# A change to a kernel

A Trainium2 kernel in Tile. Each change is traced through the code before it is run; then its result is given, and at the end why.

## The inputs

From the reference program:

~~~python
D_MODEL = 1024
BATCH = 1
SEQ = 512
DEPTH = 2
N_MEM = 256
BLOCK_Q = 128
MIX_WIDTH = D_MODEL
MEM_WIDTH = D_MODEL // 4
MAIN_WIDTH = MIX_WIDTH - MEM_WIDTH
MEM_HEADS = 4
MEM_DIM = MEM_WIDTH // MEM_HEADS
MLA_V = 64
MLA_HEADS = MAIN_WIDTH // MLA_V
MLA_NOPE = 64
MLA_ROPE = 32
MLA_QK = MLA_NOPE + MLA_ROPE
Q_LORA = 384
KV_LORA = 256
ROPE_THETA = 10000.0
MAX_POS_OFFSET = 4096
FOX_DIM = 64
FOX_HEADS = MAIN_WIDTH // FOX_DIM
EPS = 1e-6
N_A = (DEPTH + 1) // 2
N_B = DEPTH // 2
A_IN = Q_LORA + KV_LORA + MLA_ROPE + MEM_WIDTH + MIX_WIDTH
B_IN = 3 * MAIN_WIDTH + FOX_HEADS + MEM_WIDTH + MIX_WIDTH
CHUNK = 64
HGRN_BLOCK = 16
SB_BLOCK = 128
N_EVEN = (DEPTH + 1) // 2
N_ODD = DEPTH // 2
A_HEADS = 4
A_DK = 128
A_DV = 128
A_QK = A_HEADS * A_DK
A_V = A_HEADS * A_DV
B_HEADS = 4
B_HD = 128
B_WIDTH = B_HEADS * B_HD
P_EVEN = 2 * A_QK + 2 * A_V + 3 * B_WIDTH
MIX_EVEN = A_V + B_WIDTH
C_HEADS = 8
C_DQK = 64
C_DV = 128
C_QK = C_HEADS * C_DQK
C_V = C_HEADS * C_DV
def setup_inputs(seed=0):
    out = dict(first_inputs(seed))
    for name, value in second_inputs(seed + 1).items():
        if name != "x":
            out[name + "_2"] = value
    return out
def setup_inputs(seed=0):
    import zlib
    import numpy as np
    out = dict(_drawn_inputs(seed))
    spreads = {}
    factors = {'norm_pre': 2.839,
     'norm_post': 4.898,
     'mem_norm': 8.0,
     'q_norm_a': 6.825,
     'kv_norm_a': 4.431,
     'ada_b_2': 2.892,
     'norm_mix_g_2': 8.0,
     'norm_ffn_g_2': 8.0,
     'hgrn_norm_g_2': 8.0,
     'odd_conv_b_2': 64.0,
     'odd_norm_g_2': 64.0,
     'ffn_conv_b_2': 21.402,
     'final_g_2': 8.195,
     'odd_conv_w_2': 5.505}
    for name, (base, spread) in spreads.items():
        noise = np.random.default_rng([zlib.crc32(name.encode()), seed]).standard_normal(out[name].shape)
        drawn = base * np.exp(spread * noise) if base else spread * noise
        out[name] = jnp.asarray(drawn.astype(out[name].dtype))
    for name, factor in factors.items():
        out[name] = (out[name] * factor).astype(out[name].dtype)
    return out
~~~

## The kernel

This version passes the check below. Parts that the changes do not touch are left out, as marked.

~~~python
from contextlib import ExitStack
import numpy as np
import concourse.bass as bass
import concourse.tile as tile
from concourse import mybir
F32 = mybir.dt.float32
F32R = mybir.dt.float32r
BF16 = mybir.dt.bfloat16
I32 = mybir.dt.int32
U8 = mybir.dt.uint8
AF = mybir.ActivationFunctionType
ALU = mybir.AluOpType
AX = mybir.AxisListType
PSUM = bass.MemoryType.PSUM
S = 512
D = 1024
# ... lines 17 to 22 stand in the diff
    out = np.zeros((w.shape[0], len(idx)), w.dtype)
    at = idx >= 0
    out[:, at] = w[:, idx[at]]
    return out
UNIT = 1024
def _units(kt, c, by_token):
    if kt * c <= UNIT:
        return [(0, kt, 0, c)]
# ... lines 31 to 34 left out
def _chunk(w, by_token=False):
    k, c = w.shape
    w = w.reshape(k // 128, 128, c).transpose(1, 0, 2)
    return np.concatenate([np.ascontiguousarray(w[:, k0:k1, c0:c1]).ravel()
                           for k0, k1, c0, c1 in _units(k // 128, c, by_token)])
# ... lines 40 to 87 left out
SQ4 = [_r(256 * i, 256 * i + 256) for i in range(4)]
# ... lines 89 to 93 left out
    def add(name, a):
        VOFF[name] = (sum(p.shape[1] for p in parts), a.shape[1])
        parts.append(a.astype(a.dtype))
# ... lines 97 to 151 left out
def _pack(i):
# ... lines 153 to 170 left out
    put("w_even_out", f("even_w_out_2")[0], SQ4)
    put("w_odd", f("odd_w_in_2")[0], _plan_odd(), (1, 4, 7, 10))
    put("w_odd_out", f("odd_w_out_2")[0], SQ4)
    for l in range(2):
        put(f"w_fin{l}", f("ffn_w_in_2")[l], _plan_ffn_in())
        w = f("ffn_w_out_2")[l]
        a[f"w_fout{l}"] = np.concatenate(
# ... lines 178 to 195 stand in the diff
        self.sm = P("sm", 4)
        self.fillers, self.late = [], 1000
        self.ps_acc = P("ps_acc", 2, space=PSUM)
        self.ps_sc = P("ps_sc", 2, space=PSUM)
        self.ps_tr = P("ps_tr", 2, space=PSUM)
        self.ps_o = P("ps_o", 2, space=PSUM)
    def q(self, dt=F32):
        return self.quad.tile([128, 4, S], dt, name="quad", tag="quad")
    def pairs(self):
        while True:
            t = self.q(F32R)
            yield t[:, 0], t[:, 1]
            yield t[:, 2], t[:, 3]
    def p2(self, dt=F32):
        return self.ph.tile([128, S], dt, name="ph", tag="ph")
    def h(self, dt=F32):
        return self.hd.tile([128, S], dt, name="hd", tag="hd")
    def tm(self, dt=F32):
        return self.tmp.tile([128, S], dt, name="tmp", tag="tmp")
    def s(self, n):
        return self.sm.tile([128, n], F32, name="sm", tag=f"sm{n}")
    def acc(self):
        return self.ps_acc.tile([128, S], F32, name="acc", tag="acc")
    def v(self, name, k=None):
        o, n = VOFF[name]
        return self.vecs[:, o:o + n] if k is None else self.vecs[:, o + k:o + k + 1]
    def fill(self, n=1):
        for _ in range(n):
            if self.fillers:
                with self.tc.high_priority(offset=-self.late):
                    self.fillers.pop(0)()
    def act_set(self, name):
        self.tc.keep_in_program_order(self.nc.scalar.preload_act_table_set(name))
    def split(self, src, out):
        hi, lo = out
        self.nc.scalar.copy(hi, src)
        self.nc.vector.tensor_tensor(lo, src, hi.bitcast(F32), op=ALU.subtract)
        return hi, lo
    def weights(self, name, off, kt, c, by_token=False):
        nc = self.nc
        units = _units(kt, c, by_token)
        got = {}
        def load(u):
            k0, k1, c0, c1 = units[u]
            kn, cn = k1 - k0, c1 - c0
            o = off + sum(128 * (b - a) * (e - d) for a, b, d, e in units[:u])
            view = lambda t: t[:, :kn * cn].rearrange("p (k c) -> p k c", c=cn)
            st = self.wst.tile([128, UNIT], F32, name="wst", tag="wst")
            d = self.ap[name]
            nc.sync.dma_start(st[:, :kn * cn], bass.AP(tensor=d.tensor, offset=d.offset + o,
                                                       ap=[[kn * cn, 128], [1, kn * cn]]))
            hi = self.whl.tile([128, UNIT], F32R, name="whi", tag="whi")
            lo = self.whl.tile([128, UNIT], F32R, name="wlo", tag="wlo")
            nc.scalar.copy(hi[:, :kn * cn], st[:, :kn * cn])
            nc.vector.tensor_tensor(lo[:, :kn * cn], st[:, :kn * cn], hi[:, :kn * cn].bitcast(F32), op=ALU.subtract)
            return view(hi), view(lo)
        def get(k, c0, n):
            for u, (k0, k1, a, b) in enumerate(units):
                if k0 <= k < k1 and a <= c0 < b:
                    if u not in got:
                        got[u] = load(u)
                    hi, lo = got[u]
                    return hi[:, k - k0, c0 - a:c0 - a + n], lo[:, k - k0, c0 - a:c0 - a + n]
        return get, c
    def mm3(self, out, lh, ll, rh, rl, start, stop):
        mm = self.nc.tensor.matmul
        mm(out, lh, rh, start=start, stop=False)
        mm(out, lh, rl, start=False, stop=False)
        mm(out, ll, rh, start=False, stop=stop)
    def chunks(self, name, plan, kt):
        off = 0
        for c in plan:
# ... lines 268 to 305 stand in the diff
        nc.vector.tensor_reduce(nm, ps[:, :n], axis=AX.X, op=ALU.max, negate=True)
        P = self.tmp.tile([128, S], F32, name="P", tag="tmp")[:, :n]
        sm = self.s(1)
        nc.scalar.activation(P, ps[:, :n], AF.Exp, bias=nm, accum_out=sm)
        rs = self.s(1)
        nc.vector.reciprocal(rs, sm)
        nc.vector.tensor_scalar(P, P, rs, None, op0=ALU.mult)
        tr = self.ps_tr.tile([128, S], F32, name="tr", tag="tr")
# ... lines 314 to 327 left out
            ps = self.ps_sc.tile([128, S], F32, name="sc", tag="sc")
# ... lines 329 to 345 left out
        Y[j] = self.split(gate, next(self.ynew))
# ... lines 347 to 354 left out
                    ps = self.ps_sc.tile([128, S], F32, name="sc", tag="sc")
# ... lines 356 to 361 left out
    def setup(self):
        nc, cst, ap = self.nc, self.cst, self.ap
# ... lines 364 to 385 left out
        self.negones = cst.tile([128, 128], F32, name="negones")
        nc.vector.memset(self.negones, -1.0)
        self.one = cst.tile([128, 1], F32, name="one")
# ... lines 389 to 391 left out
        self.mod = []
        self.km, self.vm = [], []
    def rope_tables(self):
# ... lines 395 to 397 left out
        nc.scalar.dma_start(pi_, bass.AP(tensor=p.tensor, offset=p.offset, ap=[[0, 128], [1, S]]))
# ... lines 399 to 406 left out
        for i in range(2):
            m, ph, phn = (self.rope_c[:, c:c + 1] for c in (2 * i, 2 * i + 1, 4 + i))
# ... lines 409 to 416 left out
            nc.vector.tensor_scalar(ang, ang, ph, float(np.float32(3.1415925)), op0=ALU.add, op1=ALU.min)
            nc.vector.tensor_scalar(ang, ang, float(np.float32(-3.1415925)), None, op0=ALU.max)
            t = self.p2()
            nc.scalar.activation(t, ang, AF.Sin)
            out.append(t)
        self.rope = out
    def mem_kv(self):
# ... lines 424 to 430 stand in the diff
            hi, lo = mh[:, k], ml[:, k]
# ... lines 432 to 444 stand in the diff
        vm = self.cst.tile([128, 2, 256], F32, name=f"vm{l}")
        self.km.append(km)
        self.vm.append(vm)
        def ev_k(i, ps):
            nc.vector.tensor_tensor(km[:, i], ps, self.rm, op=ALU.mult)
        def ev_v(i, ps):
            nc.scalar.activation(vm[:, i], ps, AF.Copy, scale=self.rmT[:, i:i + 1])
        self.gemm_t(self.weights(f"w_mem{l}", 0, KT, 256), self.M, ev_k, n=256)
        self.gemm_n(self.weights(f"w_mem{l}", KT * 128 * 256, KT, 256, True), self.M, ev_v, nt=2)
    def modulations(self):
        nc = self.nc
        self.cs = self.cst.tile([128, KT], F32, name="cs")
        nc.scalar.activation(self.cs, self.v("c"), AF.Silu)
        ps = self.ps_o.tile([128, S], F32, name="adaps", tag="o")
# ... lines 459 to 498 stand in the diff
            self.nc.vector.scalar_tensor_tensor(o, ps, scale, self.r, op0=ALU.mult, op1=ALU.mult)
            return o
        return ev
    def gates(self, name, offs, X):
        G = [self.q(), self.q()]
        G = [G[k // 4][:, k % 4] for k in range(KT)]
        for n, o in enumerate(offs):
            def ev(i, ps):
                g = G[2 * n + i]
# ... lines 508 to 537 stand in the diff
        nc.vector.tensor_tensor(self.r2, self.r, self.r, op=ALU.mult)
        offs = [o for o, _ in self.chunks("w_in0", _plan_in0(), KT)]
        W = lambda i: self.weights("w_in0", offs[i], KT, 256)
        new = self.pairs()
        CQ, CK = [], []
        ssq, ssk = self.sumsq(), self.sumsq()
        def low(dst, ss, gain):
            def ev(ps):
                g = self.v(gain, len(dst))
                hi, lo = next(new)
                nc.scalar.activation(hi, ps, AF.Copy, scale=g)
                nc.vector.scalar_tensor_tensor(lo, ps, g, hi.bitcast(F32), op0=ALU.mult, op1=ALU.subtract)
                ss.add(ps)
                dst.append((hi, lo))
# ... lines 552 to 567 left out
        qm = []
        evm = self.scaled(0.125)
        self.gemm_t(W(3), X, lambda i, ps: qm.append(evm(ps)))
        eq = self.low_rank(ssq.total(), "q_norm", 384)
        fq = self.tm()
        nc.vector.scalar_tensor_tensor(fq, eq, 96.0 ** -0.5, self.r, op0=ALU.mult, op1=ALU.mult)
        FQ = [self.p2() for e in range(2)]
# ... lines 575 to 577 left out
            nc.vector.tensor_copy(FQ[e][b:b + 64], fq[b:b + 64])
        ek = self.low_rank(ssk.total(), "kv_norm", 256)
# ... lines 580 to 586 stand in the diff
                nc.scalar.activation(V[i][:, 384 * g:384 * g + 384], ps, AF.Copy, scale=fkT[:, i:i + 1])
            self.gemm_n(self.weights("w_vup", o, 2, c, True), CK, ev_v)
        G = self.gates("w_in0", offs[4:], X)
        Y, self.ynew = [None] * KT, self.pairs()
        self.act_set(LN_EXP)
        self.mem_attention(0, qm, G, Y)
        oq = [o for o, _ in self.chunks("w_qup", _plan_qup(), 3)]
        ok = [o for o, _ in self.chunks("w_kup", _plan_kup(), 2)]
        for j in range(6):
            Q = []
            def ev_q(i, ps):
                q = self.h()
                nc.vector.tensor_tensor(q, ps, FQ[i], op=ALU.mult)
                Q.append(q)
            kb = KB[j % 2]
            def ev_k(i, ps):
                nc.vector.tensor_tensor(kb[0:64, 0], ps[0:64], fk[0:64], op=ALU.mult)
                nc.vector.tensor_tensor(kb[64:128, 1], ps[64:128], fk[64:128], op=ALU.mult)
            self.gemm_t(self.weights("w_qup", oq[j], 3, 256), CQ, ev_q)
            self.gemm_t(self.weights("w_kup", ok[j], 2, 128), CK, ev_k)
# ... lines 607 to 614 stand in the diff
    def log_sigmoid(self, z, out):
        nc = self.nc
        nc.scalar.activation(out, z, AF.Abs)
# ... lines 618 to 631 stand in the diff
            z, l, F, o = self.tm(), self.tm(), self.tm(), self.tm()
            nc.vector.tensor_tensor(z, ps, self.r, op=ALU.mult)
# ... lines 634 to 637 left out
            for dst, a in ((LF, 0), (RF, 64)):
                nc.vector.memset(dst[64 - a:128 - a].bitcast(F32), -1.0 if a == 0 else 1.0)
                hi = self.tm(F32R)
                nc.vector.tensor_copy(hi[a:a + 64], F[a:a + 64])
                nc.vector.tensor_copy(dst[a:a + 32], hi[a:a + 32].bitcast(F32))
# ... lines 643 to 656 stand in the diff
        self.mem_attention(1, qm, G, Y)
        evk = self.scaled(1.0)
        for j in range(6):
            QK = []
            self.gemm_t(W(9 + j), X, lambda i, ps: QK.append((evm if i == 0 else evk)(ps)))
            PTs = []
            for e in range(2):
                lf = self.h(F32R)
                nc.vector.tensor_scalar(lf, LF.bitcast(F32), self.hot[:, 2 * j + e:2 * j + e + 1], None, op0=ALU.mult)
                r = slice(64 * e, 64 * e + 64)
# ... lines 667 to 704 stand in the diff
        junk = self.tm()
        i = 0
        for ps in ps_list:
            for u in range(ps.shape[1]):
                nc.scalar.activation(junk[:, 128 * i:128 * i + 128], ps[:, u, :128], AF.Square, accum_out=ss[:, i:i + 1])
                i += 1
        if rd is not None:
            nc.vector.tensor_tensor(ss, ss, rd, op=ALU.mult)
# ... lines 713 to 715 left out
        nc.gpsimd.tensor_tensor(c, ss, self.mhalf, op=ALU.pow)
        if rd is not None:
            nc.vector.tensor_tensor(c, c, rd, op=ALU.mult)
        on = self.tm().rearrange("p (i d) -> p i d", d=128)
        i = 0
        for ps in ps_list:
# ... lines 722 to 724 left out
            i += u
        tr = self.ps_tr.tile([128, S], F32, name="tr", tag="tr")
# ... lines 727 to 733 stand in the diff
        lb, om = self.cst.tile([128, 4], F32, name="lb"), self.cst.tile([128, 4], F32, name="om")
        z = self.v("lb")
        e, c = self.s(4), self.s(4)
        nc.vector.tensor_tensor(e, z, z, op=ALU.subtract)
        nc.scalar.activation(e, e, AF.Exp)
        nc.vector.reciprocal(c, e)
# ... lines 740 to 746 stand in the diff
        Y, self.ynew = [None] * KT, self.pairs()
# ... lines 748 to 760 stand in the diff
                def ev(i, ps):
                    if i == 0:
                        nc.scalar.activation(f, ps, AF.Sigmoid)
                        nc.scalar.activation(k, ps, AF.Sigmoid, scale=-1.0)
                        nc.vector.tensor_scalar(f, f, om[:, h:h + 1], lb[:, h:h + 1], op0=ALU.mult, op1=ALU.add)
                        nc.vector.tensor_scalar(k, k, om[:, h:h + 1], None, op0=ALU.mult)
                    else:
                        nc.scalar.copy(q, ps)
                        nc.vector.tensor_tensor(qf, ps, f, op=ALU.mult)
# ... lines 770 to 772 left out
        for p in range(2):
            V = self.vp.tile([128, 2, 768], F32, name="V", tag="V").rearrange("p a b -> p (a b)")
            V = V[:, :1024].rearrange("p (a b) -> p a b", b=256)
            self.gemm_n(W(8 + 3 * p), X, lambda i, ps: nc.scalar.copy(V[:, i], ps))
            for u in range(2):
                h = 2 * p + u
                q, k = (self.h() for _ in range(2))
                def ev(i, ps):
                    if i == 0:
                        nc.scalar.activation(q, ps, AF.Copy, scale=128.0 ** -0.5)
                    else:
# ... lines 784 to 790 stand in the diff
        Sd, So = St[:, :512].rearrange("p (j t) -> p j t", t=128), St[:, 512:1280]
        nc.gpsimd.memset(Sd, 0.0)
        tot = f
        for l in range(-1, 9):
            a = q if l < 0 else qf
            if l >= 1:
# ... lines 797 to 803 left out
                if l < 8:
                    nt = self.tm()[:, :nb]
                    nc.vector.tensor_tensor(nt, tv[:, :, 0], tv[:, :, 1], op=ALU.mult)
                    tot = nt
            ps = self.ps_sc.tile([128, S], F32, name="sc", tag="sc")
# ... lines 809 to 825 left out
        off = {0: 0, 1: 384, 2: 640}
# ... lines 827 to 831 left out
        tr = self.head_norm([po], None)
        yt = self.tm()
        nc.vector.scalar_tensor_tensor(yt, tr, self.v("hgrn_g", h), gate, op0=ALU.mult, op1=ALU.mult)
        Y[h] = self.split(yt, next(self.ynew))
    def stick_head(self, h, q, k, V, Y):
# ... lines 837 to 840 left out
        for j in reversed(range(4)):
            a = 128 * j
            d = slice(a, a + 128)
            ps = self.ps_sc.tile([128, S], F32, name="sc", tag="sc")
# ... lines 845 to 851 left out
            for m in range(3, j, -1):
                nc.tensor.matmul(ps[:, 128 * m:], self.negones, L[:, m, 128 * m:], start=False, stop=False,
# ... lines 854 to 857 left out
        for j in range(4):
            nc.tensor.matmul(po[:, 128 * j:], V[:, j], A[:, j, 128 * j:], start=j == 0, stop=j == 3)
# ... lines 860 to 868 stand in the diff
        g = slice(32, 40)
        a = self.p2()
        M = self.p2()
        aT = self.cst.tile([128, 4, 8], F32, name="aT")
        en = self.cst.tile([128, 4, 8], F32, name="en")
        nhot = self.cst.tile([128, 8], F32, name="nhot")
        nc.vector.tensor_scalar(nhot, self.hot[:, 0:8], -1.0, None, op0=ALU.mult)
        def ev_gate(i, ps):
# ... lines 877 to 885 left out
            nc.vector.tensor_tensor(a[g], ig[g], F[g], op=ALU.subtract)
# ... lines 887 to 889 left out
            for t in range(4):
                for u, w in ((0, a), (1, F)):
# ... lines 892 to 898 stand in the diff
            V = V[:, :1032].rearrange("p (a u b) -> p a u b", u=2, b=129)
# ... lines 900 to 906 stand in the diff
                nc.scalar.activation(o, ps, AF.Sigmoid)
                O.append(o)
            def ev_qk(i, ps):
                c = p + 4 * i
                y = self.h()
                nc.scalar.activation(y, ps, AF.Identity, bias=self.v("ocb", c), scale=self.v("ocw3", c))
                for s in range(1, 4):
                    nc.vector.scalar_tensor_tensor(y[:, s:], ps[:, :S - s], self.v(f"ocw{3 - s}", c), y[:, s:],
# ... lines 915 to 926 stand in the diff
        pm = self.ps_tr.tile([128, S], F32, name="tr", tag="tr")
        nc.tensor.matmul(pm, nhot[g, h:h + 1].to_broadcast([8, 128]), M[g], start=True, stop=True)
        E = self.tm()
# ... lines 930 to 935 left out
            ps = self.ps_sc.tile([128, S], F32, name="sc", tag="sc")
# ... lines 937 to 943 left out
        for u in range(2):
            po = self.ps_sc.tile([128, 2, 129], F32, name="sc", tag="sc")
            for i in range(2):
                tt = 2 * u + i
                for j in range(tt + 1):
                    nc.tensor.matmul(po[:, i], Wt[:, j, 128 * tt:128 * tt + 128], V[:, j], start=j == 0, stop=j == tt)
            nc.scalar.activation(dd[:, 2 * u:2 * u + 2], po[:, :, 128], AF.Abs)
            pieces.append(po)
        nc.vector.tensor_tensor(dd, dd, en[:, :, h], op=ALU.max)
        rd = self.s(4)
        nc.vector.reciprocal(rd, dd)
        tr = self.head_norm(pieces, None, rd)
# ... lines 956 to 1009 stand in the diff
    e.rope_tables()
    e.modulations()
    e.act_set(LN_EXP)
# ... lines 1013 to 1023 stand in the diff
    import concourse.bacc as bacc
# ... lines 1025 to 1027 left out
    ap["out"] = nc.dram_tensor("out_0_dram", (128, KT, S), F32, kind="ExternalOutput").ap()
# ... lines 1029 to 1038 left out
~~~

## The check

Each version is built for the chip and then run in the instruction-level simulator with its race detector on. The run must end, and the outputs must be finite and agree with the reference within bounds. A version can fail by a data race, a semaphore race, a deadlock, NaN or inf, wrong values, a read of memory that it has not written, or a refusal by the build. The simulator fills memory that was never written with NaN and refuses most reads of bytes that still belong to an earlier tile. Tile gives a tile its slot at its first write; tiles of one tag take their slots in the order in which the code first writes them, while other ready work may be reordered; a deadlock over slots is found when the kernel is built.

## Change 1, to the kernel above

~~~diff
--- before.py
+++ after.py
@@ -17,6 +17,8 @@
 KT = D // 128
 EPS = 1e-6
 NEG = -1e30
+FULL = slice(0, S)
+HALVES = (slice(0, 256), slice(256, 512))
 LN_EXP = "natural_log_exp_and_others"
 def _cols(w, idx):
     idx = np.asarray(idx)
@@ -178,18 +180,18 @@
             [_chunk(w[128 * g0:128 * g1, 256 * n:256 * n + 256]) for g0, g1 in FFN_GROUPS for n in range(4)])
         w = f("ada_w_2")[l]
         a[f"w_ada{l}"] = np.concatenate(
-            [_chunk(w[128 * k:128 * k + 128, 512 * n:512 * n + 512]) for n in range(12) for k in range(KT)])
+            [_chunk(w[256 * k:256 * k + 256, 256 * n:256 * n + 256]) for n in range(24) for k in range(KT // 2)])
     return a
 class _Emit:
     def __init__(self, ctx, tc, ap):
         self.tc, self.nc, self.ap = tc, tc.nc, ap
         P = lambda name, bufs, **k: ctx.enter_context(tc.tile_pool(name=name, bufs=bufs, **k))
         self.cst = P("cst", 1)
-        self.wst = P("wst", 3)
-        self.whl = P("whl", 3)
+        self.wst = P("wst", 2)
+        self.whl = P("whl", 4)
         self.quad = P("quad", 11)
-        self.ph = P("ph", 6)
-        self.hd = P("hd", 6)
+        self.ph = P("ph", 5)
+        self.hd = P("hd", 5)
         self.vp = P("vp", 2)
         self.adap = P("adap", 1)
         self.tmp = P("tmp", 4)
@@ -268,38 +270,76 @@
             c = c if isinstance(c, int) else len(c)
             yield off, c
             off += kt * 128 * c
+    def tile_t(self, ps, get, c0, X, sp=FULL):
+        kt = len(X)
+        for k, (xh, xl) in enumerate(X):
+            wh, wl = get(k, c0, 128)
+            self.mm3(ps, wh, wl, xh[:, sp], xl[:, sp], k == 0, k == kt - 1)
+    def tile_n(self, ps, get, c, X, i):
+        kt = len(X)
+        t = slice(128 * i, 128 * i + 128)
+        for k, (xh, xl) in enumerate(X):
+            wh, wl = get(k, 0, c)
+            self.mm3(ps, xh[:, t], xl[:, t], wh, wl, k == 0, k == kt - 1)
     def gemm_t(self, w, X, evac, n=S):
         get, c = w
-        kt = len(X)
         for i in range(c // 128):
             ps = self.acc()
-            for k, (xh, xl) in enumerate(X):
-                wh, wl = get(k, 128 * i, 128)
-                self.mm3(ps[:, :n], wh, wl, xh[:, :n], xl[:, :n], k == 0, k == kt - 1)
+            self.tile_t(ps[:, :n], get, 128 * i, X, slice(0, n))
             evac(i, ps[:, :n])
     def gemm_n(self, w, X, evac, nt=4):
         get, c = w
-        kt = len(X)
         for i in range(nt):
             ps = self.acc()
-            for k, (xh, xl) in enumerate(X):
-                t = slice(128 * i, 128 * i + 128)
-                wh, wl = get(k, 0, c)
-                self.mm3(ps[:, :c], xh[:, t], xl[:, t], wh, wl, k == 0, k == kt - 1)
+            self.tile_n(ps[:, :c], get, c, X, i)
             evac(i, ps[:, :c])
-    def sumsq(self, n=S):
-        return _SumSq(self, n)
+    def gemm_first(self, X, n, ts):
+        tiles = []
+        for u, ((get, c), evac) in enumerate(ts):
+            for i in range(2):
+                if n is None and u == 0:
+                    ps = self.acc()
+                else:
+                    ps = self.ps_sc.tile([128, S], F32, name="sc", tag="sc")
+                tiles.append((ps, get, i, evac))
+        for h, sp in enumerate(HALVES):
+            if n is not None:
+                (get, c), evac = n
+                for i in (2 * h, 2 * h + 1):
+                    ps = self.acc()
+                    self.tile_n(ps[:, :c], get, c, X, i)
+                    evac(i, ps[:, :c])
+            for ps, get, i, evac in tiles:
+                self.tile_t(ps[:, sp], get, 128 * i, X, sp)
+        for ps, get, i, evac in tiles:
+            evac(i, ps)
+    def gemm_last(self, name, off, kt, X, evac, after):
+        W = lambda i: self.weights(name, off + i * kt * 128 * 128, kt, 128)[0]
+        last = 3
+        for i in range(KT - last):
+            ps = self.acc()
+            self.tile_t(ps, W(i), 0, X)
+            evac(i, ps, FULL)
+        ws = {i: W(i) for i in range(KT - last, KT)}
+        for sp in HALVES:
+            for i in ws:
+                ps = self.acc()
+                self.tile_t(ps[:, :256], ws[i], 0, X, sp)
+                evac(i, ps[:, :256], sp)
+            after(sp)
+    def sumsq(self, pe=False):
+        return _SumSq(self, pe)
     def rstd(self, ss, dim, n=S, out=None):
         r = out if out is not None else self.tm()[:, :n]
         self.nc.scalar.activation(r, ss, AF.Ln, bias=self.eps, scale=-1.0 / dim)
         self.nc.scalar.activation(r, r, AF.Exp, scale=-0.5)
         return r
-    def columns(self, row, nt, out):
+    def columns(self, row, tiles, out):
         ps = self.ps_o.tile([128, S], F32, name="colps", tag="o")
-        for i in range(nt):
+        for i in tiles:
             self.nc.tensor.matmul(ps[:, i:i + 1], row[0:1, 128 * i:128 * i + 128], self.one[0:1],
                                   start=True, stop=True)
-        self.nc.vector.tensor_copy(out, ps[:, :nt])
+        self.nc.vector.tensor_copy(out[:, tiles[0]:tiles[-1] + 1], ps[:, tiles[0]:tiles[-1] + 1])
     def softmax_pt(self, PT, tt, ps, n):
         nc = self.nc
         nm = self.s(1)
@@ -424,7 +464,7 @@
         nc, n = self.nc, 256
         mt = self.q().rearrange("p q t -> p (q t)").rearrange("p (k t) -> p k t", t=n)
         nc.sync.dma_start(mt, self.ap["memT"])
-        ss = self.sumsq(n)
+        ss = self.sumsq()
         M = []
         mh, ml = (self.q(F32R).rearrange("p q t -> p (q t)").rearrange("p (k t) -> p k t", t=n) for _ in range(2))
         for k in range(KT):
@@ -432,13 +472,13 @@
             g = self.v("mem_norm", k)
             nc.scalar.activation(hi, mt[:, k], AF.Copy, scale=g)
             nc.vector.scalar_tensor_tensor(lo, mt[:, k], g, hi.bitcast(F32), op0=ALU.mult, op1=ALU.subtract)
-            ss.add(mt[:, k])
+            ss.add(mt[:, k], slice(0, n))
             M.append((hi, lo))
         self.M = M
-        self.rm = self.cst.tile([128, n], F32, name="rm")
-        self.rstd(ss.total(), D, n, self.rm)
+        self.rm = self.h()[:, :n]
+        self.rstd(ss.total(slice(0, n)), D, n, self.rm)
         self.rmT = self.cst.tile([128, 2], F32, name="rmT")
-        self.columns(self.rm, 2, self.rmT)
+        self.columns(self.rm, range(2), self.rmT)
     def mem_layer(self, l):
         nc = self.nc
         km = self.cst.tile([128, 2, 256], F32, name=f"km{l}")
@@ -459,40 +499,33 @@
         for l in range(2):
             m = self.cst.tile([128, 48], F32, name=f"mod{l}")
             self.mod.append(m)
-            for n in range(12):
+            for n in range(24):
                 self.fillers.append(lambda l=l, n=n: self.ada(l, n, ps[:, 64 * l:64 * l + 48]))
             self.fillers.append(lambda l=l, m=m: nc.vector.tensor_tensor(
                 m, ps[:, 64 * l:64 * l + 48], self.v(f"ada_b{l}"), op=ALU.add))
     def ada(self, l, n, ps):
         nc = self.nc
-        acc = self.adap.tile([128, S], F32, name="ada_acc", tag="ada_acc")
+        acc = self.adap.tile([128, 256], F32, name="ada_acc", tag="ada_acc")
+        d = self.ap[f"w_ada{l}"]
         for k in range(KT):
-            st = self.adap.tile([128, S], F32, name="ada_st", tag="ada_st", bufs=2)
-            d = self.ap[f"w_ada{l}"]
-            nc.sync.dma_start(st, bass.AP(tensor=d.tensor, offset=d.offset + (KT * n + k) * 128 * S,
-                                            ap=[[S, 128], [1, S]]))
-            c = self.cs[:, k:k + 1]
+            if k % 2 == 0:
+                st = self.adap.tile([128, 2, 256], F32, name="ada_st", tag="ada_st", bufs=2)
+                nc.sync.dma_start(st.rearrange("p k c -> p (k c)"),
+                                  bass.AP(tensor=d.tensor, offset=d.offset + (KT * n + k) * 128 * 256,
+                                          ap=[[512, 128], [1, 512]]))
+            c, w = self.cs[:, k:k + 1], st[:, k % 2]
             if k == 0:
-                nc.vector.tensor_scalar(acc, st, c, None, op0=ALU.mult)
+                nc.vector.tensor_scalar(acc, w, c, None, op0=ALU.mult)
             else:
-                nc.vector.scalar_tensor_tensor(acc, st, c, acc, op0=ALU.mult, op1=ALU.add)
-        for i in range(4):
-            nc.tensor.matmul(ps[:, 4 * n + i:4 * n + i + 1], acc[:, 128 * i:128 * i + 128], self.one, start=True, stop=True)
+                nc.vector.scalar_tensor_tensor(acc, w, c, acc, op0=ALU.mult, op1=ALU.add)
+        for i in range(2):
+            nc.tensor.matmul(ps[:, 2 * n + i:2 * n + i + 1], acc[:, 128 * i:128 * i + 128], self.one, start=True, stop=True)
     def pre_norm(self, l):
-        nc = self.nc
-        ss = self.sumsq()
-        X = []
-        new = self.pairs()
+        n = _PreNorm(self, l)
         for k in range(KT):
-            g = self.v(f"norm_pre{l}", k)
-            hi, lo = next(new)
-            nc.scalar.activation(hi, self.x[:, k], AF.Copy, scale=g)
-            nc.vector.scalar_tensor_tensor(lo, self.x[:, k], g, hi.bitcast(F32), op0=ALU.mult, op1=ALU.subtract)
-            ss.add(self.x[:, k])
-            X.append((hi, lo))
-        self.r = self.p2()
-        self.rstd(ss.total(), D, S, self.r)
-        return X
+            n.add(k, FULL)
+        n.run(FULL)
+        return n.X
     def scaled(self, scale=1.0):
         def ev(ps):
             o = self.h()
@@ -508,30 +541,32 @@
                 self.nc.vector.tensor_tensor(g, ps, self.r, op=ALU.mult)
                 self.nc.scalar.activation(g, g, AF.Silu)
             self.gemm_t(self.weights(name, o, KT, 256), X, ev)
-            self.fill()
+            self.fill(2)
         return G
-    def out_first(self, l, Y):
+    def out_first(self, l, Y, nxt):
         nc = self.nc
         ss = self.sumsq()
         R = [self.q(), self.q()]
         R = [R[k // 4][:, k % 4] for k in range(KT)]
-        for n, (o, c) in enumerate(self.chunks(f"w_out{l}", SQ4, KT)):
-            def ev(i, ps):
-                nc.scalar.copy(R[2 * n + i], ps)
-                ss.add(ps)
-            self.gemm_t(self.weights(f"w_out{l}", o, KT, 256), Y, ev)
-        r = self.rstd(ss.total(), D)
-        for k in range(KT):
-            nc.vector.tensor_tensor(R[k], R[k], r, op=ALU.mult)
-            nc.vector.scalar_tensor_tensor(self.x[:, k], R[k], self.v(f"norm_post{l}", k), self.x[:, k],
-                                           op0=ALU.mult, op1=ALU.add)
+        def ev(i, ps, sp):
+            nc.scalar.activation(R[i][:, sp], ps, AF.Copy, scale=self.v(f"norm_post{l}", i))
+            ss.add(ps, sp)
+        def after(sp):
+            r = self.rstd(ss.total(sp), D, 256)
+            for k in range(KT):
+                e = nc.gpsimd if k % 2 else nc.vector
+                e.tensor_tensor(R[k][:, sp], R[k][:, sp], r, op=ALU.mult)
+                nc.vector.tensor_tensor(self.x[:, k, sp], R[k][:, sp], self.x[:, k, sp], op=ALU.add)
+                nxt.add(k, sp)
+            nxt.run(sp)
+        self.gemm_last(f"w_out{l}", 0, KT, Y, ev, after)
     def low_rank(self, ss, gains, dim):
         nc = self.nc
         f = self.tm()
         nc.vector.tensor_tensor(f, ss, self.r2, op=ALU.mult)
         self.rstd(f, dim, S, f)
         return f
-    def block_a(self):
+    def block_a(self, nxt):
         nc = self.nc
         X = self.pre_norm(0)
         self.r2 = self.p2()
@@ -580,7 +615,7 @@
         fk = self.p2()
         nc.vector.tensor_tensor(fk, ek, self.r, op=ALU.mult)
         fkT = self.cst.tile([128, 4], F32, name="fkT")
-        self.columns(fk, 4, fkT)
+        self.columns(fk, range(4), fkT)
         V = self.values()
         for g, (o, c) in enumerate(self.chunks("w_vup", _plan_vup(), 2)):
             def ev_v(i, ps):
@@ -607,8 +642,8 @@
             PTs = [self.causal_scores(Q[e], kb[:, e]) for e in range(2)]
             po = self.pv_pair(PTs, [V[s][:, 128 * j:128 * j + 128] for s in range(4)], 4)
             self.gated(po, G[j], Y, j)
-            self.fill()
-        self.out_first(0, Y)
+            self.fill(2)
+        self.out_first(0, Y, nxt)
     def values(self):
         t = [self.vp.tile([128, 2, 768], F32, name="V", tag="V") for _ in range(2)]
         return [t[i // 2][:, i % 2] for i in range(4)]
@@ -618,14 +653,22 @@
         nc.scalar.activation(out, out, AF.Exp, scale=-1.0)
         nc.scalar.activation(out, out, AF.Ln, bias=self.one[:out.shape[0]] if out.shape[0] == 128 else 1.0)
         nc.vector.scalar_tensor_tensor(out, z, 0.0, out, op0=ALU.min, op1=ALU.subtract)
-    def block_b(self):
-        nc = self.nc
-        X = self.pre_norm(1)
+    def block_b(self, pre, nxt):
+        nc = self.nc
+        X = pre.X
         plan = _plan_in1()
         offs = [o for o, _ in self.chunks("w_in1", plan, KT)]
         W = lambda i: self.weights("w_in1", offs[i], KT, len(plan[i]), i in (1, 2, 3))
-        rT = self.cst.tile([128, 4], F32, name="rT")
-        self.columns(self.r, 4, rT)
+        V = self.values()
+        def ev_v(g):
+            def ev(i, ps):
+                nc.scalar.activation(V[i][:, 256 * g:256 * g + 256], ps, AF.Copy, scale=pre.rT[:, i:i + 1])
+            return ev
+        qm = []
+        evm = self.scaled(0.125)
+        self.gemm_first(X, (W(1), ev_v(0)), [(W(4), lambda i, ps: qm.append(evm(ps)))])
+        self.gemm_n(W(2), X, ev_v(1))
+        self.gemm_n(W(3), X, ev_v(2))
         LF = self.p2(F32R)
         RF = self.p2(F32R)
         def ev_f(i, ps):
@@ -643,14 +686,6 @@
                 nc.vector.tensor_tensor(dst[a + 32:a + 64], F[a + 32:a + 64], hi[a + 32:a + 64].bitcast(F32),
                                         op=ALU.subtract)
         self.gemm_t(W(0), X, ev_f)
-        V = self.values()
-        for g in range(3):
-            def ev_v(i, ps):
-                nc.scalar.activation(V[i][:, 256 * g:256 * g + 256], ps, AF.Copy, scale=rT[:, i:i + 1])
-            self.gemm_n(W(1 + g), X, ev_v)
-        qm = []
-        evm = self.scaled(0.125)
-        self.gemm_t(W(4), X, lambda i, ps: qm.append(evm(ps)))
         G = self.gates("w_in1", offs[5:9], X)
         Y, self.ynew = [None] * KT, self.pairs()
         self.act_set(LN_EXP)
@@ -667,38 +702,21 @@
                 PTs.append(self.causal_scores(QK[0][r], QK[1][r], (lf, RF)))
             po = self.pv_pair(PTs, [V[s][:, 128 * j:128 * j + 128] for s in range(4)], 4)
             self.gated(po, G[j], Y, j)
-            self.fill()
-        self.out_first(1, Y)
-    def modulate(self, l, which):
-        nc = self.nc
-        g = self.v(f"{which}_g{l}")
-        b = 0 if which == "mix" else 24
-        mod = self.mod[l]
-        G = self.s(8)
-        nc.vector.scalar_tensor_tensor(G, mod[:, b + 8:b + 16], 1.0, g, op0=ALU.add, op1=ALU.mult)
-        ss = self.sumsq()
-        for k in range(KT):
-            ss.add(self.x[:, k])
-        r = self.rstd(ss.total(), D)
-        X = []
-        new = self.pairs()
-        for k in range(KT):
-            u = self.tm()
-            nc.vector.tensor_tensor(u, self.x[:, k], r, op=ALU.mult)
-            nc.vector.tensor_scalar(u, u, G[:, k:k + 1], mod[:, b + k:b + k + 1], op0=ALU.mult, op1=ALU.add)
-            X.append(self.split(u, next(new)))
-        return X
-    def residual(self, l, which, name, base, Y, kt):
+            self.fill(2)
+        self.out_first(1, Y, nxt)
+    def residual(self, l, which, name, base, Y, kt, nxt=None):
         b = 16 if which == "mix" else 40
-        off = base
-        for c in range(4):
-            def ev(i, ps):
-                k = 2 * c + i
-                self.nc.vector.scalar_tensor_tensor(self.x[:, k], ps, self.mod[l][:, b + k:b + k + 1], self.x[:, k],
-                                                    op0=ALU.mult, op1=ALU.add)
-            self.gemm_t(self.weights(name, off, kt, 256), Y, ev)
-            off += kt * 128 * 256
-        return off
+        def ev(k, ps, sp=FULL):
+            self.nc.vector.scalar_tensor_tensor(self.x[:, k, sp], ps, self.mod[l][:, b + k:b + k + 1],
+                                                self.x[:, k, sp], op0=ALU.mult, op1=ALU.add)
+            if nxt is not None:
+                nxt.add(k, sp)
+        if nxt is None:
+            for k in range(KT):
+                self.gemm_t(self.weights(name, base + k * kt * 128 * 128, kt, 128), Y, lambda i, ps: ev(k, ps))
+        else:
+            self.gemm_last(name, base, kt, Y, ev, nxt.run)
+        return base + kt * 128 * 1024
     def head_norm(self, ps_list, cols, rd=None):
         nc = self.nc
         ss = self.s(4)
@@ -727,7 +745,7 @@
         for i in range(4):
             nc.tensor.transpose(tr[:, 128 * i:128 * i + 128], on[:, i], self.ident)
         return tr
-    def even(self):
+    def even(self, pre, nxt):
         nc = self.nc
         self.mhalf = self.cst.tile([128, 4], F32, name="mhalf")
         nc.vector.memset(self.mhalf, -0.5)
@@ -740,7 +758,7 @@
         nc.vector.tensor_tensor(c, c, e, op=ALU.mult)
         nc.vector.tensor_tensor(lb, c, c, op=ALU.subtract)
         nc.vector.tensor_scalar(om, lb, -1.0, 1.0, op0=ALU.mult, op1=ALU.add)
-        X = self.modulate(0, "mix")
+        X = pre.X
         plan = _plan_even()
         offs = [o for o, _ in self.chunks("w_even", plan, KT)]
         W = lambda i: self.weights("w_even", offs[i], KT, 256, i in (0, 4, 8, 11))
@@ -748,13 +766,17 @@
         for p in range(2):
             V = self.vp.tile([128, 2, 768], F32, name="V", tag="V").rearrange("p a b -> p (a b)")
             V = V[:, :1024].rearrange("p (a b) -> p a b", b=256)
-            self.gemm_n(W(4 * p), X, lambda i, ps: nc.scalar.copy(V[:, i], ps))
             G = []
             def ev_g(i, ps):
                 g = self.h()
                 nc.scalar.activation(g, ps, AF.Silu)
                 G.append(g)
-            self.gemm_t(W(4 * p + 1), X, ev_g)
+            ev_v = lambda i, ps: nc.scalar.copy(V[:, i], ps)
+            if p == 0:
+                self.gemm_first(X, (W(0), ev_v), [(W(1), ev_g)])
+            else:
+                self.gemm_n(W(4), X, ev_v)
+                self.gemm_t(W(5), X, ev_g)
             for u in range(2):
                 h = 2 * p + u
                 f, k, q, qf = (self.h() for _ in range(4))
@@ -784,7 +806,7 @@
                         nc.scalar.copy(k, ps)
                 self.gemm_t(W(9 + 3 * p + u), X, ev)
                 self.stick_head(h, q, k, V[:, :, 128 * u:128 * u + 128], Y)
-        self.residual(0, "mix", "w_even_out", 0, Y, KT)
+        self.residual(0, "mix", "w_even_out", 0, Y, KT, nxt)
     def hgrn_head(self, h, q, qf, k, f, V, gate, Y):
         nc = self.nc
         St = self.q().rearrange("p a b -> p (a b)")
@@ -860,9 +882,9 @@
         yt = self.tm()
         nc.scalar.copy(yt, po)
         Y[4 + h] = self.split(yt, next(self.ynew))
-    def odd(self):
-        nc = self.nc
-        X = self.modulate(1, "mix")
+    def odd(self, pre, nxt):
+        nc = self.nc
+        X = pre.X
         plan = _plan_odd()
         offs = [o for o, _ in self.chunks("w_odd", plan, KT)]
         W = lambda i: self.weights("w_odd", offs[i], KT, len(plan[i]), i in (1, 4, 7, 10))
@@ -892,7 +914,6 @@
                     nc.tensor.matmul(pc[:, u, t], w[g, 128 * t:128 * t + 128], self.ident[g, g], start=True, stop=True)
             nc.vector.tensor_copy(aT, pc[:, 0])
             nc.scalar.activation(en, pc[:, 1], AF.Exp, scale=-1.0)
-        self.gemm_t(W(0), X, ev_gate)
         Y, self.ynew = [None] * KT, self.pairs()
         for p in range(4):
             V = self.vp.tile([128, 2, 768], F32, name="V", tag="V").rearrange("p a b -> p (a b)")
@@ -900,7 +921,6 @@
             nc.vector.memset(V[:, :, :, 128:129], 1.0)
             def ev_v(i, ps):
                 nc.scalar.copy(V[:, i, :, :128], ps.rearrange("p (u d) -> p u d", d=128))
-            self.gemm_n(W(1 + 3 * p), X, ev_v)
             O, QK = [], []
             def ev_o(i, ps):
                 o = self.h()
@@ -915,12 +935,17 @@
                                                    op0=ALU.mult, op1=ALU.add)
                 nc.scalar.activation(y, y, AF.Silu)
                 QK.append(y)
-            self.gemm_t(W(2 + 3 * p), X, ev_o)
+            if p == 0:
+                self.gemm_first(X, (W(1), ev_v), [(W(2), ev_o)])
+                self.gemm_t(W(0), X, ev_gate)
+            else:
+                self.gemm_n(W(1 + 3 * p), X, ev_v)
+                self.gemm_t(W(2 + 3 * p), X, ev_o)
             self.gemm_t(W(3 + 3 * p), X, ev_qk)
             for u in range(2):
                 self.mlstm_head(2 * p + u, QK[0][64 * u:64 * u + 64], QK[1][64 * u:64 * u + 64], V[:, :, u], O[u],
                                 a, M, aT, en, nhot, Y)
-        self.residual(1, "mix", "w_odd_out", 0, Y, KT)
+        self.residual(1, "mix", "w_odd_out", 0, Y, KT, nxt)
     def mlstm_head(self, h, q, k, V, og, a, M, aT, en, nhot, Y):
         nc = self.nc
         g = slice(32, 40)
@@ -956,54 +981,121 @@
         yt = self.tm()
         nc.vector.scalar_tensor_tensor(yt, tr, self.v("odd_g", h), og, op0=ALU.mult, op1=ALU.mult)
         Y[h] = self.split(yt, next(self.ynew))
-    def ffn(self, l):
-        nc = self.nc
-        X = self.modulate(l, "ffn")
+    def ffn(self, l, pre, nxt):
+        nc = self.nc
+        X = pre.X
         base = 0
+        def pair(j, U, new):
+            y = self.tm()
+            def ev(i, ps):
+                if i == 0:
+                    nc.scalar.activation(y, ps, AF.Identity, bias=self.v(f"fcb{l}", j), scale=self.v(f"fcw{l}2", j))
+                    for s in (1, 2):
+                        nc.vector.scalar_tensor_tensor(y[:, s:], ps[:, :S - s], self.v(f"fcw{l}{2 - s}", j), y[:, s:],
+                                                       op0=ALU.mult, op1=ALU.add)
+                    nc.scalar.activation(y, y, AF.Gelu_apprx_tanh)
+                else:
+                    nc.vector.tensor_tensor(y, y, ps, op=ALU.mult)
+                    U.append(self.split(y, next(new)))
+            return self.weights(f"w_fin{l}", j * KT * 128 * 256, KT, 256), ev
         for g0, g1 in FFN_GROUPS:
-            U = []
-            new = self.pairs()
-            for j in range(g0, g1):
-                y = self.tm()
-                def ev(i, ps):
-                    if i == 0:
-                        nc.scalar.activation(y, ps, AF.Identity, bias=self.v(f"fcb{l}", j), scale=self.v(f"fcw{l}2", j))
-                        for s in (1, 2):
-                            nc.vector.scalar_tensor_tensor(y[:, s:], ps[:, :S - s], self.v(f"fcw{l}{2 - s}", j),
-                                                           y[:, s:], op0=ALU.mult, op1=ALU.add)
-                        nc.scalar.activation(y, y, AF.Gelu_apprx_tanh)
-                    else:
-                        nc.vector.tensor_tensor(y, y, ps, op=ALU.mult)
-                        U.append(self.split(y, next(new)))
-                self.gemm_t(self.weights(f"w_fin{l}", j * KT * 128 * 256, KT, 256), X, ev)
-                self.fill()
-            base = self.residual(l, "ffn", f"w_fout{l}", base, U, g1 - g0)
-    def final(self):
-        nc = self.nc
-        ss = self.sumsq()
+            U, new = [], self.pairs()
+            if g0 == 0:
+                self.gemm_first(X, None, [pair(j, U, new) for j in range(2)])
+            for j in range(g0 + 2 if g0 == 0 else g0, g1):
+                w, ev = pair(j, U, new)
+                self.gemm_t(w, X, ev)
+                self.fill(2)
+            base = self.residual(l, "ffn", f"w_fout{l}", base, U, g1 - g0, nxt if g1 == 22 else None)
+class _SumSq:
+    def __init__(self, e, pe):
+        self.e, self.pe, self.acc, self.ps, self.n = e, pe, None, {}, {}
+    def add(self, src, sp=FULL):
+        e, nc, key = self.e, self.e.nc, (sp.start, sp.stop)
+        n = sp.stop - sp.start
+        first = key not in self.n and (0, S) not in self.n
+        self.n[key] = self.n.get(key, 0) + 1
+        if self.pe:
+            q = e.tm()[:, :n]
+            nc.scalar.activation(q, src, AF.Square)
+            if first:
+                self.ps[key] = e.ps_tr.tile([128, S], F32, name="tr", tag="tr")[:, :n]
+            nc.tensor.matmul(self.ps[key], e.negones, q, start=first, stop=self.n[key] == KT)
+            return
+        if self.acc is None:
+            self.acc = e.tmp.tile([128, S], F32, name="ssacc", tag="ssacc", bufs=2)
+        if first:
+            nc.scalar.activation(self.acc[:, sp], src, AF.Square)
+        else:
+            q = e.tm()[:, :n]
+            nc.scalar.activation(q, src, AF.Square)
+            nc.vector.tensor_tensor(self.acc[:, sp], self.acc[:, sp], q, op=ALU.add)
+    def total(self, sp=FULL):
+        if self.pe:
+            return self.ps[sp.start, sp.stop]
+        n = sp.stop - sp.start
+        ps = self.e.ps_tr.tile([128, S], F32, name="tr", tag="tr")
+        self.e.nc.tensor.matmul(ps[:, :n], self.e.negones, self.acc[:, sp], start=True, stop=True)
+        return ps[:, :n]
+class _Next:
+    def __init__(self, e, pe=False):
+        self.e, self.X, self.new, self.pe, self.ss = e, [], e.pairs(), pe, None
+    def operand(self, k):
+        if k == len(self.X):
+            self.X.append(next(self.new))
+        return self.X[k]
+    def square(self, k, sp):
+        if self.ss is None:
+            self.ss = self.e.sumsq(self.pe)
+        self.ss.add(self.e.x[:, k, sp], sp)
+    def add(self, k, sp):
+        self.square(k, sp)
+class _PreNorm(_Next):
+    def __init__(self, e, l):
+        super().__init__(e)
+        self.l, self.rT = l, None
+    def add(self, k, sp):
+        e, nc, g = self.e, self.e.nc, self.e.v(f"norm_pre{self.l}", k)
+        hi, lo = self.operand(k)
+        x = e.x[:, k, sp]
+        nc.scalar.activation(hi[:, sp], x, AF.Copy, scale=g)
+        nc.vector.scalar_tensor_tensor(lo[:, sp], x, g, hi[:, sp].bitcast(F32), op0=ALU.mult, op1=ALU.subtract)
+    def run(self, sp):
+        e = self.e
         for k in range(KT):
-            ss.add(self.x[:, k])
-        r = self.rstd(ss.total(), D)
+            self.square(k, sp)
+        if self.rT is None:
+            e.r = e.p2()
+            self.rT = e.cst.tile([128, 4], F32, name=f"rT{self.l}")
+        e.rstd(self.ss.total(sp), D, sp.stop - sp.start, e.r[:, sp])
+        e.columns(e.r, range(sp.start // 128, sp.stop // 128), self.rT)
+class _Modulated(_Next):
+    def __init__(self, e, l, which, pe=False):
+        super().__init__(e, pe)
+        self.l, self.which, self.G = l, which, None
+    def run(self, sp):
+        e, nc = self.e, self.e.nc
+        b = 0 if self.which == "mix" else 24
+        mod, n = e.mod[self.l], sp.stop - sp.start
+        if self.G is None:
+            self.G = e.s(8)
+            nc.vector.scalar_tensor_tensor(self.G, mod[:, b + 8:b + 16], 1.0, e.v(f"{self.which}_g{self.l}"),
+                                           op0=ALU.add, op1=ALU.mult)
+        r = e.rstd(self.ss.total(sp), D, n)
         for k in range(KT):
-            y = self.tm()
-            nc.vector.scalar_tensor_tensor(y, self.x[:, k], self.v("final_g", k), r, op0=ALU.mult, op1=ALU.mult)
-            nc.sync.dma_start(self.ap["out"][:, k], y)
-class _SumSq:
-    def __init__(self, e, n):
-        self.e, self.n, self.acc = e, n, None
-    def add(self, src):
-        e, nc = self.e, self.e.nc
-        if self.acc is None:
-            self.acc = e.tmp.tile([128, S], F32, name="ssacc", tag="ssacc", bufs=1)[:, :self.n]
-            nc.scalar.activation(self.acc, src, AF.Square)
-        else:
-            q = e.tm()[:, :self.n]
-            nc.scalar.activation(q, src, AF.Square)
-            nc.vector.tensor_tensor(self.acc, self.acc, q, op=ALU.add)
-    def total(self):
-        ps = self.e.ps_tr.tile([128, S], F32, name="tr", tag="tr")
-        self.e.nc.tensor.matmul(ps[:, :self.n], self.e.negones, self.acc, start=True, stop=True)
-        return ps[:, :self.n]
+            hi, lo = self.operand(k)
+            u = e.tm()[:, :n]
+            nc.vector.tensor_tensor(u, e.x[:, k, sp], r, op=ALU.mult)
+            nc.vector.tensor_scalar(u, u, self.G[:, k:k + 1], mod[:, b + k:b + k + 1], op0=ALU.mult, op1=ALU.add)
+            e.split(u, (hi[:, sp], lo[:, sp]))
+class _Final(_Next):
+    def run(self, sp):
+        e, n = self.e, sp.stop - sp.start
+        r = e.rstd(self.ss.total(sp), D, n)
+        for k in range(KT):
+            y = e.tm()[:, :n]
+            e.nc.vector.scalar_tensor_tensor(y, e.x[:, k, sp], e.v("final_g", k), r, op0=ALU.mult, op1=ALU.mult)
+            e.nc.sync.dma_start(e.ap["out"][:, k, sp], y)
 def _emit(ctx, tc, ap, stop=None):
     e = _Emit(ctx, tc, ap)
     e.setup()
@@ -1013,11 +1105,14 @@
     e.mem_kv()
     e.mem_layer(0)
     e.mem_layer(1)
-    stages = [("h0", e.block_a), ("h1", e.block_b), ("xm0", e.even),
-              ("xf0", lambda: e.ffn(0)), ("xm1", e.odd), ("xf1", lambda: e.ffn(1)), ("out", e.final)]
+    b, mix0, ffn0 = _PreNorm(e, 1), _Modulated(e, 0, "mix", True), _Modulated(e, 0, "ffn")
+    mix1, ffn1 = _Modulated(e, 1, "mix"), _Modulated(e, 1, "ffn")
+    stages = [("h0", lambda: e.block_a(b)), ("h1", lambda: e.block_b(b, mix0)), ("xm0", lambda: e.even(mix0, ffn0)),
+              ("xf0", lambda: e.ffn(0, ffn0, mix1)), ("xm1", lambda: e.odd(mix1, ffn1)),
+              ("xf1", lambda: e.ffn(1, ffn1, _Final(e)))]
     for name, f in stages:
         f()
-        if name is not None and name == stop and stop != "out":
+        if name == stop:
             tc.nc.sync.dma_start(ap["out"], e.x)
             return
 def _build(arrays, stop=None):
~~~

### Trace

1. Hunks in order.
- `FULL`, `HALVES`: new column slices.
- `w_ada` repack: 256-row by 256-column blocks.
- Pools: `wst` 3 to 2, `whl` 3 to 4 (two tags), `ph` and `hd` 6 to 5.
- `tile_t`, `tile_n`, `gemm_first`, `gemm_last`: tags `acc`, `sc`, `whi`, `wlo`.
- `sumsq`/`columns`: new arguments. `rm` moves from `cst` to `hd`.
- `ada`: 24 pieces, `st` `[128,2,256]`, `fill(2)`.
- `out_first`, `residual`: column halves feeding `nxt`; a GpSimd multiply on `R`.
- `block_b`, `even`, `odd`, `ffn`: X from `pre.X`, first products through `gemm_first`.
- `_SumSq` with `pe`, `_Next` and its subclasses, stage list.

2. Ada layout. A block has kt=2, c=256, product 512, under `UNIT`, so it is one unit laid out p, (k c). The read offset `(KT * n + k) * 128 * 256` at n=0,k=2 is 65536, exactly one block of 2*128*256; at n=23,k=6 it is block 95, the last. The `[[512,128],[1,512]]` pattern matches. PSUM columns `2*n+i` run 0..47. Each matmul has start=True in the shared bank: the Trainium skill says this clears bits and not data, so earlier columns survive.

3. Filler timing. There are 50 fillers, mod0 being complete at the 25th and mod1 at the 50th. `block_a` runs 4*2+6*2=20, `block_b` 20 more. mod0 is first read by `mix0.run` in `out_first(1)`, after 40. `ffn(0)` skips two fills but makes 20 calls of `fill(2)`, so the last ten run before `mix1.run` reads mod1. Written before read.

4. Weight layout of `gemm_last`. Data are still packed in 256-column chunks, now read as 128-column ones at `off + i*kt*128*128`. With kt=8 a 256-column chunk is 2048 and must split; the body of `_units` is left out. A split into 128-column units is what the old `get(k, 128 * i, 128)` across all k needs to fit 1024, and makes both layouts identical. For a kt of 5 to 8 this holds; `FFN_GROUPS` is left out. Nothing printed contradicts it.

5. Weight slots. `gemm_last` keeps three units over both halves; `whl` has 4. `gemm_first` in `block_b` keeps two by-token units plus two 128-column units: 4. In `ffn` two pairs of two units: 4. Exactly enough, each freed by the h=1 trip.

6. PSUM in `gemm_first`. With `n` given, `n` uses the two `acc` and the tiles use the two `sc`. In `ffn`, u=0 takes two `acc` and u=1 two `sc`. The second half's start=True in a bank whose first half is already stopped clears bits only; both halves' data are read afterwards. Does an interleaved group get cleared? No: each half's group finishes before the other half of that bank starts.

7. `_SumSq` keys. In `gemm_last` the first five adds are FULL, then halves. For `acc`, `first` is False for (0,256) because `(0, S)` is in `n`, so halves add onto `acc[:, sp]`. With `pe`, such a mix would look up an unset `self.ps[key]`. Does `mix0` meet it? It goes to `out_first(1, Y, nxt)`, whose `after` calls `nxt.add(k, sp)` with halves only: eight adds on (0,256), first at k=0, stop at the eighth, then `total` returns that tile. No mixed key. `tr` demand is one total and one accumulator: two slots.

8. `_PreNorm`. `add` writes hi and lo halves; `run` squares x, both halves taking the fresh-write branch. `ssacc` holds `out_first`'s sum and `b`'s: two, bufs=2. `e.r` is replaced only inside `run`, after `block_a`'s uses of the old one. `rT` columns 0:2, then 2:4, are written before `ev_v` reads `pre.rT[:, i:i+1]`.

9. Quads at `out_first`: Y 4, R 2, next X 4, total 10 of 11, with X and G of the old block dead. `residual`: Y 4, X 4. The GpSimd multiply has R and r in SBUF, with no PSUM operand, which the skill's ban requires.

10. SBUF change: wst -4096, whl +8192, ph -2048, hd -2048, ada_acc -1024, ssacc +2048, rm -1024: zero, plus a second tiny rT. No growth of note.

11. `ph` at 5. Around FQ: two rope tables, r, r2, FQ0, then FQ1 is a sixth unless a rope table is dead. The lines that use rope (552-567, 575-577) are left out, so this cannot be settled. `fk` comes after r2's last read.

12. `hd` at 5. In `even`, G holds two, then `f, k, q, qf` four: six named tiles, five slots. G is read only at the end of `hgrn_head`. First writes run G0, G1, f, k, q, qf; does qf wait for ever? By `a = q if l < 0 else qf`, q is wanted only for l=-1, whose printed operand q does not need qf. If those products are scheduled while qf waits, q is released and qf takes its slot. k and f are already written, and `Sd`'s memset is independent. The l=-1 consumers are among lines 809-825, left out.

13. Would the scheduler go past a blocked write? The passing code had `ssacc` at one slot, with `ssq` and `ssk` both alive: `ssk.add(ps)` comes before `ssq.total()` is called for `low_rank`. The only release of ssq's slot is that later-coded total, so ready work was already brought forward there. The same movement frees q. This is a plausible closure, not a certain one.

14. Among the other `hd` users, `block_b` has QK 2 and lf 2; `odd` O 2 and QK 2; `rm` is dead after `mem_layer(1)`. All fit 5.

15. Remaining names: `pair` binds j and y per call, so closures are safe; `_Final` writes both halves of all k; `lambda i, ps: ev(k, ps)` is run at once within its trip.

16. Weighing. Numbers, layouts, PSUM flags and first writes hold. The sole serious risk is a slot deadlock at build, first over `hd` in `even` and next over `ph` in `block_a`. The riskiest new access is qf's first write with five `hd` slots, and `a = q if l < 0 else qf` is the line that lets q go early. A pass is forecast, with deadlock as the alternative.

Verdict before the run: it passes the check (chance of passing: 66 in 100).

### Result

The version passed the check.

## Why change 1 passed

A near version deadlocked:

~~~text
DeadlockException: Deadlock detected!
Tile ssacc_3152 (needed by I-3153, InstActivation from kernel.py::1026) is waiting for a slot of tag 'ssacc' (without tag= or offset=, a tile's tag is its name) of pool 'tmp' (bufs=1); all of that tag's slots are held by ssacc_2864.
Tile acc_3243 (needed by I-3244, InstMatmult from kernel.py::264) is waiting for a slot of tag 'acc' (without tag= or offset=, a tile's tag is its name) of pool 'ps_acc' (bufs=2); all of that tag's slots are held by acc_3185, acc_3214.
[cut]
~~~

From that version to this one (the hunks that bear on the fault; 9 others are left out):

~~~diff
--- before.py
+++ after.py
@@ -1022,5 +1024,5 @@
             return
         if self.acc is None:
-            self.acc = e.tmp.tile([128, S], F32, name="ssacc", tag="ssacc", bufs=1)
+            self.acc = e.tmp.tile([128, S], F32, name="ssacc", tag="ssacc", bufs=2)
         if first:
             nc.scalar.activation(self.acc[:, sp], src, AF.Square)
~~~

The riskiest place is `out_first(0)`, the one `gemm_last` call across which two `ssacc` sums live at once. Inside `after` for the first half, `nxt.run(sp)` starts the sum of `b`, while the sum of `out_first` is still needed for columns 256:512. `bufs=2` gives each its own slot.

With `bufs=1` the near version stopped there. `ssacc_3152`, needed by the `InstActivation` of line 1026, which by the hunk's line numbers is the fresh Square into `self.acc[:, sp]`, waits for `ssacc_2864`. That slot is freed only by the second `ss.total(sp)`, which needs three more `acc` tiles squared.

Those squares take `tm()` slots, and first writes of a tag go in code order. `b`'s squares for k=1 to 4 fill the four `tmp` slots, since their adds wait on the k=0 write, and k=5 to 7 queue ahead of the second half's. So two `acc` tiles stay held, and the third, `acc_3243`, waits. The ids 3185, 3214 and 3243 are 29 apart, as three like tiles would be. The `tmp` link is likely, as the message is cut there.

The rule is in the section "The check" and in the message. `out_first(1)` escapes because `mix0` sums in PSUM (`pe`); `residual` has only one sum. The older `ssq` and `ssk` shared one slot safely: `ssq.total()` needs no further `tmp` slot.

On a chip. No chip run of this version is shown, and a pass in the simulator leaves that open.

The trace in hindsight. The forecast was right. Step 8 decided it: "`ssacc` holds `out_first`'s sum and `b`'s: two, bufs=2". It did not follow what one slot would do, and step 16 ranked `hd` and `ph` first, passing over the place where the near version locked.

Recounted: 50 fillers, 40 pops before `mix0.run`, which needs 25, four weight units in `gemm_first`, ten quads, a byte change of zero apart from one small `rT`.

Steps 4, 11 and 12 rested on left-out lines (`_units`, `FFN_GROUPS`, the rope uses, the l=-1 products), and step 13 was an inference about reordering, drawn from `ssq` and `ssk`. The result settles that five `ph` and five `hd` slots suffice in this build.

To carry over. When a stage is split into halves and the next stage's running sum starts between them, count the sums alive across both halves, and check whether the old sum's last reader needs slots of another tag that the new sum's blocked work fills first.
